# A change to a kernel

A Trainium2 kernel in raw Bass. Each change is traced through the code before it is run; then its result is given, and at the end why.

## The inputs

From the reference program:

~~~python
D_MODEL = 1024
BATCH = 1
SEQ = 1024
DEPTH = 1
DEC_BATCH = 8
DEC_SEQ = 1
PAST_LEN = 2048
PAGE_SIZE = 128
N_HEADS = 8
KV_HEADS = 2
HEADS_PER_GROUP = N_HEADS // KV_HEADS
HEAD_DIM = 64
Q_DIM = N_HEADS * HEAD_DIM
KV_DIM = KV_HEADS * HEAD_DIM
CMP_LEN = 32
CMP_STRIDE = 16
CMP_HID = 2 * HEAD_DIM
SEL_LEN = 64
N_SEL_BLOCKS = 16
WINDOW = 512
Q_BLOCK = 128
GM_GROUPS = 4
GM_CHUNK = 128
GM_DIM = D_MODEL // 2
GM_GROUP_DIM = GM_DIM // GM_GROUPS
D_FF = -(-8 * D_MODEL // (3 * 256)) * 256
PLE_DIM = 256
N_BUCKETS = 32
MAX_DISTANCE = 128
EPS = 1e-6
NEG_INF = -1e30
FORCE_SCORE = 1e6
IN_DIM = Q_DIM + 6 * KV_DIM + 3 * N_HEADS + 2 * GM_DIM + 2 * D_MODEL
kernel_name = 'nsa_gmlp_parallel_hybrid_step'
~~~

The reference program's inputs, by name, type and shape:

~~~text
x_prompt: float32 [1, 1024, 1024]
x_sample: float32 [8, 1, 1024]
cache_cmp_kv: float32 [1, 160, 128, 2, 2, 64]
cache_slc_kv: float32 [1, 160, 128, 2, 2, 64]
state_win_kv: float32 [1, 8, 512, 2, 2, 64]
page_table: int32 [8, 16]
p_prompt: float32 [1, 1, 1024, 256]
p_sample: float32 [1, 8, 1, 256]
rel_bias: float32 [32, 8]
ln_mix_pre: float32 [1, 1024]
w_in: float32 [1, 1024, 4376]
cmp_pe_k: float32 [1, 32, 64]
cmp_w1_k: float32 [1, 2048, 128]
cmp_w2_k: float32 [1, 128, 64]
cmp_pe_v: float32 [1, 32, 64]
cmp_w1_v: float32 [1, 2048, 128]
cmp_w2_v: float32 [1, 128, 64]
gm_ln_g: float32 [1, 512]
gm_ln_b: float32 [1, 512]
gm_ws: float32 [1, 4, 128, 128]
gm_bs: float32 [1, 4, 128]
w_branch_nsa: float32 [1, 512, 1024]
w_branch_gm: float32 [1, 512, 1024]
w_out: float32 [1, 1024, 1024]
ln_mix_post: float32 [1, 1024]
ln_ffn_pre: float32 [1, 1024]
w_ffn_gate: float32 [1, 1024, 2816]
w_ffn_up: float32 [1, 1024, 2816]
w_ffn_down: float32 [1, 2816, 1024]
ln_ffn_post: float32 [1, 1024]
w_ple: float32 [1, 256, 1024]
w_ple_gate: float32 [1, 1024, 1024]
ln_ple_post: float32 [1, 1024]
~~~

## The kernel

This version passes the check below. Parts that the changes do not touch are left out, as marked.

~~~python
import itertools
from contextlib import ExitStack
import concourse.bass as bass
from concourse import mybir
F32 = mybir.dt.float32
F32R = mybir.dt.float32r
I32 = mybir.dt.int32
ALU = mybir.AluOpType
ACT = mybir.ActivationFunctionType
AX = mybir.AxisListType.X
P = 128
D = 1024
T = 1024
B = 8
N = T + B
# ... lines 16 to 25 left out
NCS = 127
NSEL = 33
TOPK = 16
EPS = 1e-6
NEG = -1e30
FORCE = 1e6
Q0, KV0, GATE0, U0, V0, GA0, GB0 = 0, 512, 1280, 1304, 1816, 2328, 3352
GM = 512
OH_CMP, OH_SELF, OH_WIN = 0, NCS, NCS + B
OH_SLC = OH_WIN + 512
OH_ALL = OH_SLC + 2048
def tokens(ap):
    return ap.rearrange("p (n w) -> p n w", n=NT)
def chunks(ap, n):
    return ap.rearrange("p (c t) -> p c t", c=n)
class Core:
    pass
class Stage:
    def __init__(self, k, name):
        self.k, self.name, self.stack, self.mine = k, name, ExitStack(), []
    def __enter__(self):
        self.stack.__enter__()
        return self
    def sems(self, names):
        new = [self.k.nc.alloc_semaphore(f"{self.name}_{n}") for n in names.split()]
        self.mine += new
        return new
    def psum(self, what, shape):
        return self.stack.enter_context(self.k.nc.psum_tensor(f"{self.name}_{what}", shape, F32))
    def block(self):
        return self.stack.enter_context(self.k.nc.Block())
    def __exit__(self, *a):
        self.stack.__exit__(*a)
        self.k.used += self.mine
def build(nc, g, out, scratch, kept):
    with ExitStack() as ctx:
        k = Core()
        k.nc, k.g, k.out, k.scratch, k.kept = nc, g, out, scratch, kept
        def sb(name, shape, dt=F32):
            return ctx.enter_context(nc.sbuf_tensor(name, shape, dt))
        base = -(-nc.sbuf_base // 32) * 32
        sizes = {"X": DC * N, "H": DC * N, "Z": 21360, "W": 2048, "CW": 4096, "E": 5632}
        sb("slab", [P, sum(sizes.values()) + 8])
        start, at = {}, base
        for n, words in sizes.items():
            start[n] = at
            at += 4 * words
        def place(name, region, shape, dt=F32, skip=0):
            return nc.alloc_sbuf_tensor_at(name, shape, dt, offset=start[region] + 4 * skip)
        k.X = place("X", "X", [P, DC, N])
        k.HL = place("HL", "X", [P, DC, N], F32R)
        k.Hr = place("Hr", "H", [P, DC * N])
        k.HH = place("HH", "H", [P, DC, N], F32R)
        k.Z = place("Z", "Z", [P, 21360])
        k.AH = place("AH", "Z", [P, FP, N], F32R)
        k.AL = place("AL", "Z", [P, FP, N], F32R, FP * N)
        k.XL = place("XL", "Z", [P, DC, N], F32R)
        k.W = place("W", "W", [P, 2, DC, P])
        k.CW = place("CW", "CW", [P, 4096])
        k.WS = place("WS", "CW", [P, 2, 2, DC, P], F32R)
        k.E = place("E", "E", [P, 5632])
        k.WB = place("WB", "E", [P, 2, 4, P], F32R, 4 * N)
        k.BH = place("BH", "Z", [P, 4, N], F32R, 8 * N)
        k.OGL = place("OGL", "Z", [P, 4, N], F32R, 13104)
        k.ONL = place("ONL", "Z", [P, 4, N], F32R, 17232)
        k.first_in = ctx.enter_context(nc.semaphore("first_in"))
        k.R1 = sb("R1", [P, N])
        k.ident = sb("ident", [P, P])
        k.ones = sb("ones", [P, P])
        k.gains = sb("gains", [P, 5, DC])
# ... lines 96 to 101 stand in the diff
        k.tiny = sb("tiny", [P, 16])
        k.tiny2 = sb("tiny2", [P, 8])
        k.KCS = sb("KCS", [P, 3, HD], F32R)
        k.KH = place("KH", "W", [P, 2, 2, T], F32R)
        k.KL = place("KL", "W", [P, 2, T], F32R, 4096)
        k.QT = place("QT", "H", [P, 2, 2, 2, P], F32R, 7168)
        k.QZ = sb("QZ", [P, 2, 2, 2, P], F32R)
        k.kvtok = k.Z[:, 0:9 * KV].rearrange("p (t f) -> p t f", f=KV)
        o = 9 * KV
        k.Q = chunks(k.Z[:, o:o + 4 * N], 4)
        k.KT3 = chunks(k.Z[:, o + 3 * N:o + 6 * N], 3)
        o += 4 * N
        k.KT = chunks(k.Z[:, o:o + 2 * N], 2)
        o += 2 * N
        k.OG = chunks(k.Z[:, o:o + 4 * N], 4)
        o += 4 * N
        k.ON = chunks(k.Z[:, o:o + 4 * N], 4)
        k.ONr = k.Z[:, o:o + 4 * N]
        k.XA = chunks(k.Z[:, o - 4 * N:o + 4 * N], 8)
        k.MT = chunks(k.Z[:, 0:8 * N], 8)
        k.MX = chunks(k.Z[:, 8 * N:16 * N], 8)
        k.F = chunks(k.Z[:, 2 * FP * N:(2 * FP + 8) * N], 8)
        k.sq = chunks(k.E[:, 2 * N:4 * N], 2)
        k.ssq = k.E[:, 4 * N:5 * N]
        k.wfull = [ctx.enter_context(nc.semaphore(f"weights_full_{i}")) for i in range(2)]
        k.wcount = [0, 0]
        k.vtok = k.E[:, 0:9 * GM].rearrange("p (t f) -> p t f", f=GM)
        k.KC = k.E[:, 0:9 * P].rearrange("p (b n) -> p b n", b=9)
        k.VC = k.E[:, 9 * P:18 * P].rearrange("p (b n) -> p b n", b=9)
        k.cmp_past = [k.ONr[:, 0:4096], k.Hr[:, 0:4096]]
        k.w1 = k.CW[:].rearrange("p (kv c m) -> p kv c m", kv=2, c=16)
        k.cmp_gathered = [ctx.enter_context(nc.semaphore(f"cmp_gathered_{i}")) for i in range(2)]
        k.w1_in = ctx.enter_context(nc.semaphore("w1_in"))
        k.kv_stored = ctx.enter_context(nc.semaphore("kv_stored"))
        xr = k.X[:].rearrange("p c t -> p (c t)")
        k.past = [x[:, 4096 * i:4096 * (i + 1)] for x in (xr, k.Hr) for i in range(2)]
        k.gathered = [ctx.enter_context(nc.semaphore(f"gathered_{i}")) for i in range(4)]
        k.NB = k.E[:, 2304:4352].rearrange("p (h j) -> p h j", h=H)
        k.BC = k.E[:, 4352:5304].rearrange("p (h m) -> p h m", h=H)
        k.WM = sb("WM", [P, P])
        k.att_in = ctx.enter_context(nc.semaphore("att_in"))
        k.rows_stored = ctx.enter_context(nc.semaphore("rows_stored"))
        k.prompt_in = ctx.enter_context(nc.semaphore("prompt_in"))
        k.used = []
        load_x(k)
        project(k)
        compress(k)
        forget_semaphores(k)
        sample_attention(k)
        prompt_attention(k)
        forget_semaphores(k)
        merge(k)
        out_projection(k)
        ffn(k)
        ple(k)
        store_y(k)
def load_x(k):
    nc, g = k.nc, k.g
    with Stage(k, "load") as st:
        xtok = k.Z[:, 0:9 * D].rearrange("p (t f) -> p t f", f=D)
        ps = st.psum("ps", [P, 3, 1024])
        tb = st.psum("tb", [P, 2, 512])
        x_in = st.sems(" ".join(f"x_in_{t}" for t in range(9)))
        gains_turned, gains_out, near_in, repeated, row_done, row_out, pid_done, eye_in, const_in, ones_set, transposed, copied_even, copied_odd, rel_in, rel_sub, pid_in, pid_mul, squared = st.sems(
            "gains_turned gains_out near_in repeated row_done row_out pid_done eye_in const_in ones_set transposed copied_even copied_odd rel_in rel_sub pid_in pid_mul squared")
        SQ = [k.Hr[:, D * t:D * (t + 1)] for t in range(TT)] + [k.E[:, 0:D]]
        w = g["w_in"]
        pages = k.sel[0:16, 0:B].bitcast(I32)
        sixteenth = k.sel[:, B:B + 1].bitcast(I32)
        far = k.sel[0:32, 16:16 + H]
# ... lines 172 to 275 left out
class SquareSum:
    def __init__(self, k, st):
        self.k = k
        self.go, self.squared, self.summed = st.sems("ssq_go ssq_squared ssq_summed")
# ... lines 280 to 292 left out
def norm_stage(k, name, src, residual=None, onto=None, spill=False, known=False):
    nc = k.nc
    with Stage(k, name) as st:
        ps = st.psum("ps", [P, NT, 512])
        squared, summed, mean, inverse, root, scaled, added_pool, added, spilled = st.sems(
# ... lines 298 to 306 left out
        def _(sp):
            if spill:
                sp.dma_start(k.kept, k.X[:].rearrange("p c t -> p (c t)")).then_inc(spilled, 16)
# ... lines 310 to 364 left out
class NormSplit:
    def __init__(self, k, st, gain, rstd):
        self.k, self.gain, self.rstd = k, gain, rstd
        self.scaled, self.hi_done, self.lo_done = st.sems("h_scaled h_hi h_lo")
# ... lines 369 to 388 left out
class GainSplit:
    def __init__(self, k, st, gain, src):
        self.k, self.gain, self.src = k, gain, src
        self.hi_done, self.lo_done = st.sems("h_hi h_lo")
# ... lines 393 to 412 left out
class RowRoot:
    def __init__(self, k, st, name):
        self.k = k
        self.rs = k.tiny[:, 0:9]
        self.cleared, self.mean, self.inverse, self.rooted = st.sems(" ".join(f"{name}_{x}" for x in ("cleared", "mean", "inverse", "rooted")))
    def clear(self, dve):
        self.k.nc.vector.memset(self.rs[:, TT:TT + 1], 1.0).then_inc(self.cleared, 1)
    def vector(self, dve, ps):
        nc = self.k.nc
        dve.wait_ge(self.cleared, 1)
# ... lines 423 to 451 left out
def project(k):
    nc, g, out, w = k.nc, k.g, k.out, k.g["w_in"]
    NG = 4
    with Stage(k, "proj") as st:
        acc = st.psum("acc", [P, 2, NT, 512])
        tp = st.psum("tp", [P, 2, 512])
        mm_done, acc_free, acted, tr_done, tp_free, hi_done, split_done, split_half, inverse, rooted, spilled, samples_copied = st.sems(
            "mm_done acc_free acted tr_done tp_free hi_done split_done split_half inverse rooted spilled samples_copied")
        gm_in, w_turned, w_masked, stats, norm, v_ready, biased, gated, smp_t, smp, v_stored = st.sems(
            "gm_in w_turned w_masked stats norm v_ready biased gated smp_t smp v_stored")
# ... lines 462 to 496 left out
        def _(sp):
            sp.dma_start(k.kept, k.Z[:, 13104:21360]).then_inc(spilled, 16)
# ... lines 499 to 684 left out
        def _(dve):
# ... lines 686 to 757 left out
            for u in range(at["q", 0], len(users)):
# ... lines 759 to 762 left out
                if users[u] == ("gm", 1):
                    dve.wait_ge(smp_t, 1)
                    for q in range(NG):
                        nc.vector.tensor_scalar(vs[:, q, :], tp[:, 1, q * B:(q + 1) * B], w00[:, q:q + 1], bs[:, q, 0:1],
                                                ALU.mult, ALU.add).then_inc(biased, 1)
                    dve.wait_ge(biased, NG)
# ... lines 769 to 782 left out
        to = k.E[:, 2048 * i:2048 * (i + 1)].rearrange("p (s r d) -> p s r d", s=2, r=16)
# ... lines 784 to 787 left out
def compress(k):
    nc, g = k.nc, k.g
    with Stage(k, "cmp") as st:
# ... lines 791 to 793 left out
        regrouped_k, regrouped_v, w2_in, w2_cleared, pe_copied, tr_done, tp_copied, pre_done, silu_done, kv_done, kv_copied, vc_cleared = st.sems(
# ... lines 795 to 944 left out
def sample_attention(k):
    nc, g = k.nc, k.g
    R = B * H
    with Stage(k, "smp") as st:
# ... lines 949 to 951 left out
        win_in = st.sems(" ".join(f"win_in_{j}" for j in range(4)))
        nb_in, cmp_set, bc_set, edge, keys_hi, keys_lo, keys_lo1, before_in, cleared, placed, qs_placed, q_ready, wide, gate_rows, gp_turned, group_out, scored_cmp, negated, exped_cmp, inverted_cmp, scaled, turned_cmp, turned_out, imp1, imp1_out, imp, imp_out, ranked, spread, mask_out, gates_done, gates_out, new_done, new_out = st.sems(
            "nb_in cmp_set bc_set edge keys_hi keys_lo keys_lo1 before_in cleared placed qs_placed q_ready wide gate_rows gp_turned group_out scored_cmp negated exped_cmp inverted_cmp scaled turned_cmp turned_out "
            "imp1 imp1_out imp imp_out ranked spread mask_out gates_done gates_out new_done new_out")
        win_done, turned, act_copied, dve_copied, self_done, scored, minimum, win_min, exped, selves, totals, pv_done, o_part, o_turned, o_done, zeroed = st.sems(
            "win_done turned act_copied dve_copied self_done scored minimum win_min exped selves totals pv_done o_part o_turned o_done zeroed")
# ... lines 958 to 973 left out
        on = [k.ONr[:, N * i:N * i + 1024] for i in range(4)]
# ... lines 975 to 988 left out
        before = on[1][0:R, 592:856]
# ... lines 990 to 1007 left out
        copied = {"act": act_copied, "dve": dve_copied}
# ... lines 1009 to 1013 left out
        def _(sp):
# ... lines 1015 to 1017 left out
            for b in range(B):
                if b == 4:
                    sp.wait_ge(pv_done, 1)
# ... lines 1021 to 1028 left out
        def _(pool):
            gather_past(k, pool, 3)
            for b in range(4, B):
                pool.wait_ge(pv_done, 1)
# ... lines 1033 to 1038 left out
            pool.wait_ge(pv_done, 2)
# ... lines 1040 to 1051 left out
        def _(pe):
# ... lines 1053 to 1098 left out
            def values(i, x):
# ... lines 1100 to 1108 left out
                if x == 3:
                    last.then_inc(pv_done, 1)
# ... lines 1111 to 1126 left out
            pe.wait_ge(q_ready, 2)
# ... lines 1128 to 1185 left out
        def _(act):
            def copy(dst, src):
                return nc.scalar.activation(dst, src, ACT.Copy)
            def keys_here(i, some):
                for q, j in some:
                    if copier[("keys", i, q, j)][0] == "act":
                        copy_keys(act, copy, act_copied, i, q, j)
            act.wait_ge(cleared, 2)
            for i in range(2):
                own = slice(i * HD, (i + 1) * HD)
                nc.scalar.activation(QM[own, :, 4 * i:4 * i + 4], k.Q[own, :, T:N].rearrange("p c b -> p b c"), ACT.Copy,
                                     scale=-1.0).then_inc(q_ready, 1)
# ... lines 1198 to 1232 left out
        def _(dve):
# ... lines 1234 to 1240 left out
            nc.vector.memset(padded, 0.0).then_inc(cleared, 1)
            nc.vector.memset(GP4, 0.0).then_inc(cleared, 1)
            dve.wait_ge(k.sel_in, 7 * 16)
            dve.wait_ge(cleared, 2)
# ... lines 1245 to 1259 left out
            dve.wait_ge(cleared, 2)
# ... lines 1261 to 1293 left out
            def keys_here(i, some):
                for q, j in some:
                    if copier[("keys", i, q, j)][0] == "dve":
                        copy_keys(dve, nc.vector.tensor_copy, dve_copied, i, q, j)
# ... lines 1298 to 1306 left out
                dve.wait_ge(k.att_in, 32)
                first = k.gtok[:, 0, :].rearrange("p (h r) -> p h r", r=3)[:, :, 0]
                nc.vector.tensor_scalar(first, first, k.tiny2[:, 6:7], None, ALU.mult).then_inc(edge, 1)
                nc.vector.tensor_scalar(k.WM[:], k.WM[:], -1.0, None, ALU.mult).then_inc(edge, 1)
            def selected_minimum(i, q):
                dve.wait_ge(scored, 5 * i + q + 1)
                dve.wait_ge(minimum, 5 * i + q + 1)
                x = sc[:, q, :].rearrange("p (r n) -> p r n", r=4)
                mask = MASK[:, i, :].unsqueeze(1).to_broadcast([P, 4, P])
                nc.vector.tensor_tensor_reduce(out=x, in0=x, in1=mask, scale=1.0, scalar=nm[:, 0:1] if q else selfs[:, 0:1],
                                               op0=ALU.add, op1=ALU.min, accum_out=nm[:, 0:1]).then_inc(minimum, 1)
            for i in range(2):
                keys_here(i, units[i][0:8])
                dve.wait_ge(self_done, i + 1)
                if i:
                    dve.wait_ge(selves, 2)
                nc.vector.tensor_copy(selfs, misc[:, 384:386]).then_inc(minimum, 1)
                for q in range(5):
                    if q < 3:
                        keys_here(i, units[i][8 + 4 * q:12 + 4 * q])
                    if q < 4:
                        selected_minimum(i, q)
                dve.wait_ge(scored, 5 * i + 5)
                nc.vector.tensor_reduce(nm[:, 1:2], sc[:, 4, :], AX, ALU.min).then_inc(win_min, 1)
                dve.wait_ge(win_min, 2 * i + 1)
                nc.vector.tensor_tensor(nm[:, 1:2], nm[:, 1:2], selfs[:, 1:2], ALU.min).then_inc(win_min, 1)
                for x in (4, 0, 1, 2, 3):
                    u = ("p", i, x, 0)
                    dve.wait_ge(turned, uses.index(u) + 1)
                    nc.vector.tensor_copy(PT[:, 4 * x:4 * x + 4], tp[:, uses.index(u) % 2, :]
                                          .rearrange("p (c j h) -> p c j h", c=4, j=4)[:, :, :, 0:H]).then_inc(dve_copied, 1)
                dve.wait_ge(exped, 3 * i + 3)
                dve.wait_ge(selves, 2 * i + 2)
                nc.vector.tensor_reduce(total, lay.rearrange("p (r x) -> p r x", r=2), AX, ALU.add).then_inc(totals, 1)
                dve.wait_ge(totals, 3 * i + 1)
                nc.vector.reciprocal(F, total).then_inc(totals, 1)
                dve.wait_ge(totals, 3 * i + 2)
                nc.vector.tensor_tensor(F, F, gates[:, i, 1:3], ALU.mult).then_inc(totals, 1)
                dve.wait_ge(totals, 3 * i + 3)
                if i:
                    dve.wait_ge(keys_hi, 3)
                    nc.vector.tensor_tensor(k.KL[g1_], k.KT[g1_, :, 0:T], k.KH[g1_, 1].bitcast(F32), ALU.subtract).then_inc(keys_lo1, 1)
                dve.wait_ge(new_out, 1)
                dve.wait_ge(pv_done, i + 1)
                a, b_ = VR[:, i, 0, :], VR[:, i, 1, :]
                nc.vector.scalar_tensor_tensor(out=a, in0=a, scalar=lay[:, 2:3], in1=misc[:, 0:P], op0=ALU.mult, op1=ALU.add).then_inc(o_part, 1)
                nc.vector.scalar_tensor_tensor(out=b_, in0=b_, scalar=lay[:, 5:6], in1=misc[:, P:2 * P], op0=ALU.mult, op1=ALU.add).then_inc(o_part, 1)
                nc.vector.tensor_scalar(OH, misc[:, 2 * P:3 * P], gates[:, i, 0:1], None, ALU.mult).then_inc(o_part, 1)
                dve.wait_ge(o_part, 5 * i + 3)
                nc.vector.scalar_tensor_tensor(out=OH, in0=a, scalar=F[:, 0:1], in1=OH, op0=ALU.mult, op1=ALU.add).then_inc(o_part, 1)
                dve.wait_ge(o_part, 5 * i + 4)
                nc.vector.scalar_tensor_tensor(out=OH, in0=b_, scalar=F[:, 1:2], in1=OH, op0=ALU.mult, op1=ALU.add).then_inc(o_part, 1)
                dve.wait_ge(o_turned, i + 1)
                for gr in range(2):
                    h0 = slice(gr * HD, (gr + 1) * HD)
                    nc.vector.tensor_copy(k.ON[h0, :, T + 4 * i:T + 4 * i + 4],
                                          misc[h0, 0:P].rearrange("p (j x) -> p x j", j=4)[:, 4 * gr:4 * gr + 4, :]).then_inc(o_done, 1)
                if i == 0:
                    attention_constants()
            dve.wait_ge(keys_lo1, 1)
            dve.wait_ge(cmp_set, 7)
            dve.wait_ge(edge, 2)
            dve.wait_ge(o_done, 4)
            dve.wait_ge(gates_out, 2)
            dve.wait_ge(group_out, 1)
def prompt_attention(k):
    nc = k.nc
    S = 8 * TT
    with Stage(k, "att") as st:
        sS = st.psum("slc", [P, 1024])
# ... lines 1377 to 1384 stand in the diff
        QT = k.QT
        small = k.tiny
        nm = [small[:, 0:3], small[:, 3:6]]
        l = [small[:, 6:9], small[:, 9:12], small[:, 12:15]]
        li = [k.tiny2[:, 0:3], k.tiny2[:, 3:6]]
        lo = [k.tiny2[:, 6:7], k.tiny2[:, 7:8]]
        plan, ng, g0, copier = [], [], [], []
        counts = {"act": 0, "dve": 0}
        for small in range(TT // 2):
            for c, t, gr in itertools.product(range(4), (small, TT - 1 - small), range(2)):
                    wb = list(range(max(0, t - 4), t + 1))
                    plan.append((t, c, gr, wb))
                    g0.append(len(copier))
                    ng.append(-(-(t + 1 + len(wb) + 1) // 4))
                    for q in range(ng[-1]):
                        who = "dve" if q == ng[-1] - 1 else "act"
                        counts[who] += 1
                        copier.append((who, counts[who]))
        copied = {"act": act_copied, "dve": dve_copied}
        S0 = [512 * gr if t < 4 else 0 for t, c, gr, wb in plan]
        W0 = [512 * gr if t < 3 else 0 for t, c, gr, wb in plan]
        CMP = [W0[s] + (448 if plan[s][0] < 3 else 640) for s in range(S)]
        def blocks(s):
            t, c, gr, wb = plan[s]
            return [P * j for j in range(t + 1)] + [1024 + P * j for j in range(len(wb))] + [1664]
        def turned(s, j):
            if s % 4 < 3:
                return flat[s % 4][:, j * P:(j + 1) * P]
            return k.kvtok[:, j % 8, (j // 8) * P:(j // 8 + 1) * P]
        def turned_group(s, q, m):
            if s % 4 < 3:
                return flat[s % 4][:, 512 * q:512 * q + m * P].rearrange("p (j n) -> p j n", n=P)
            return k.kvtok[:, 4 * (q % 2):4 * (q % 2) + m, P * (q // 2):P * (q // 2 + 1)]
        def evacuate(s, q):
            m = min(4, len(blocks(s)) - 4 * q)
            bank = (g0[s] + q) % 3
            return turned_group(s, q, m), tp[:, bank, 0:m * P].rearrange("p (j n) -> p j n", n=P)
# ... lines 1422 to 1436 stand in the diff
                _, c, gr, _ = plan[s]
                return k.QT[:, (s // 4) % 2, (s // 2) % 2, gr, :], k.QZ[:, (s // 4) % 2, (s // 2) % 2, gr, :]
            def selected_scores(s):
                t, c, gr, wb = plan[s]
                q, q_own = queries(s)
                if s % 4 == 0:
                    pe.wait_ge(q_ready, 4 * (s // 4) + 4)
                free = s - 1 if S0[s] else s
                if free > 0:
                    pe.wait_ge(exp_s, free)
                w = (t + 1) * P
                for a in range(0, w, 512):
                    e = min(w, a + 512)
                    o = sS[:, S0[s] + a:S0[s] + e]
                    nc.tensor.matmul(o, q, k.KH[:, gr, 0, a:e], start=True, stop=False)
                    last = nc.tensor.matmul(o, q_own, k.KL[:, 0, a:e], start=False, stop=True)
                last.then_inc(scored_s, 1)
            def window_scores(s):
                t, c, gr, wb = plan[s]
                q, q_own = queries(s)
                free = s - 1 if W0[s] else s
                if free > 0:
                    pe.wait_ge(exp_w, free)
                w, k0 = len(wb) * P, wb[0] * P
                for a in range(0, w, 512):
                    e = min(w, a + 512)
                    o = sW[:, W0[s] + a:W0[s] + e]
                    nc.tensor.matmul(o, q, k.KH[:, gr, 1, k0 + a:k0 + e], start=True, stop=False)
                    nc.tensor.matmul(o, q_own, k.KL[:, 1, k0 + a:k0 + e], start=False, stop=True)
                o = sW[:, CMP[s]:CMP[s] + HD]
                nc.tensor.matmul(o, q, k.KCS[:, gr, :], start=True, stop=False)
                nc.tensor.matmul(o, q_own, k.KCS[:, 2, :], start=False, stop=True).then_inc(scored_w, 1)
            def turns(s):
                t, c, gr, wb = plan[s]
                cols = blocks(s)
                for q in range(ng[s]):
                    g = g0[s] + q
                    need = 1 + (4 * q + 3 > t) + (4 * q + 3 > t + len(wb))
                    pe.wait_ge(p_ready, 3 * s + need)
                    if g >= 3:
                        who, n = copier[g - 3]
                        pe.wait_ge(copied[who], n)
                    for j, a in enumerate(cols[4 * q:4 * q + 4]):
                        last = nc.tensor.transpose(tp[:, g % 3, j * P:(j + 1) * P], PR[s % 3][:, a:a + P], k.ident[:])
                    last.then_inc(pt_done, 1)
            def products(p, half):
                t, c, _, wb = plan[2 * p]
                keys = [(b, 384) for b in range(t + 1)] + [(b, 640) for b in wb]
                n = len(keys) + 1
                span = range(0, n // 2) if half == 0 else range(n // 2, n)
                for q in range(span[0] // 4, span[-1] // 4 + 1):
                    who, m = copier[g0[2 * p + 1] + q]
                    pe.wait_ge(copied[who], m)
                if half == 0 and p:
                    pe.wait_ge(o_copied, p)
                for j, gr in [(j, gr) for j in span for gr in range(2)]:
                    o = op[gr * HD:(gr + 1) * HD, 0:P]
                    if j < n - 1:
                        b, f = keys[j]
                        last = nc.tensor.matmul(o, k.kvtok[:, b, f + gr * HD:f + (gr + 1) * HD], turned(2 * p + gr, j),
                                                start=(j == 0), stop=False)
                    else:
                        last = nc.tensor.matmul(o, k.VC[:, 8, gr * HD:(gr + 1) * HD], turned(2 * p + gr, j),
                                                start=False, stop=True)
                if half == 1:
                    last.then_inc(pv_done, 1)
            pe.wait_ge(cleared, 4)
            for s in range(S + 4):
                if s < S:
                    selected_scores(s)
                if 2 <= s < S + 2:
# ... lines 1508 to 1513 left out
        def _(act):
            def selected_exps(s):
                t, c, gr, wb = plan[s]
                if s >= 3:
                    act.wait_ge(pt_done, g0[s - 2])
                pr, b, w = PR[s % 3], s % 2, (t + 1) * P
                act.wait_ge(neg_s, s + 1)
                nc.scalar.activation(pr[:, 0:w], sS[:, S0[s]:S0[s] + w], ACT.Exp, bias=nm[b][:, 0:1], scale=-1.0,
                                     accum_out=l[s % 3][:, 0:1]).then_inc(exp_s, 1)
            def window_exps(s):
                t, c, gr, wb = plan[s]
                pr, b, w = PR[s % 3], s % 2, len(wb) * P
                act.wait_ge(neg_w, 2 * s + 2)
                nc.scalar.activation(pr[:, 1024:1024 + w], sW[:, W0[s]:W0[s] + w], ACT.Exp, bias=nm[b][:, 1:2], scale=-1.0,
                                     accum_out=l[s % 3][:, 1:2])
                nc.scalar.activation(pr[:, 1664:1664 + NCP], sW[:, CMP[s]:CMP[s] + NCP], ACT.Exp, bias=nm[b][:, 2:3], scale=-1.0,
                                     accum_out=l[s % 3][:, 2:3]).then_inc(exp_w, 1)
            def copies(s):
                for q in range(ng[s]):
                    if copier[g0[s] + q][0] == "act":
                        act.wait_ge(pt_done, g0[s] + q + 1)
                        if s >= 4:
                            act.wait_ge(pv_done, s // 2 - 1)
                        dst, src = evacuate(s, q)
                        nc.scalar.activation(dst, src, ACT.Copy).then_inc(act_copied, 1)
            def output(p):
                t, c, _, _ = plan[2 * p]
                act.wait_ge(pv_done, p + 1)
                nc.scalar.activation(k.ON[:, c, t * P:(t + 1) * P], op[:, 0:P], ACT.Copy).then_inc(o_copied, 1)
            act.wait_ge(cleared, 3)
# ... lines 1544 to 1552 left out
        def _(pool):
            for s in range(S):
                t, c, gr, wb = plan[s]
                h = c + 4 * gr
                for j, (a, w, ready) in enumerate(((0, (t + 1) * P, factor_s), (1024, len(wb) * P, factor_w), (1664, NCP, factor_w))):
# ... lines 1558 to 1560 left out
                    nc.gpsimd.tensor_scalar(x, x, li[s % 2][:, j:j + 1], k.gtok[:, t, 3 * h + r:3 * h + r + 1], ALU.mult, ALU.mult).then_inc(p_ready, 1)
        @block.vector
        def _(dve):
            def queries(i):
                t, c = plan[4 * i][0:2]
                q = k.Q[:, c, 0:T].rearrange("p (t n) -> p t n", n=P)[:, t:TT - t:TT - 1 - 2 * t, :]
                if i >= 2:
                    dve.wait_ge(scored_w, 4 * (i - 1))
                for gr in range(2):
                    own = slice(gr * HD, (gr + 1) * HD)
                    nc.vector.tensor_scalar(QT[own, i % 2, :, gr, :], q[own], -1.0, None, ALU.mult).then_inc(q_hi, 1)
                for gr in range(2):
                    own, other = slice(gr * HD, (gr + 1) * HD), slice((1 - gr) * HD, (2 - gr) * HD)
                    dve.wait_ge(q_hi, 2 * i + gr + 1)
                    nc.vector.scalar_tensor_tensor(out=QT[other, i % 2, :, gr, :], in0=q[own], scalar=-1.0,
                                                   in1=QT[own, i % 2, :, gr, :].bitcast(F32), op0=ALU.mult,
                                                   op1=ALU.subtract).then_inc(q_ready, 1)
                    nc.vector.tensor_copy(k.QZ[own, i % 2, :, gr, :], QT[own, i % 2, :, gr, :].bitcast(F32)).then_inc(q_ready, 1)
            done = [0]
            def selected_minima(s):
# ... lines 1581 to 1584 left out
                dve.wait_ge(scored_s, s + 1)
                w, top = (t + 1) * P, 3.0e38
                if w > near:
                    nc.vector.tensor_reduce(nm[b][:, 0:1], sS[:, S0[s]:S0[s] + w - near], AX, ALU.min).then_inc(biased, 1)
                    done[0] += 1
                    dve.wait_ge(biased, done[0])
                    top = nm[b][:, 0:1]
                x = sS[:, S0[s] + w - near:S0[s] + w]
                nc.vector.tensor_tensor_reduce(out=x, in0=x, in1=nb, scale=1.0, scalar=top, op0=ALU.add, op1=ALU.min,
                                               accum_out=nm[b][:, 0:1]).then_inc(neg_s, 1)
            def window_minima(s):
# ... lines 1596 to 1600 left out
                dve.wait_ge(scored_w, s + 1)
                w, top, far = len(wb) * P, 3.0e38, 0
                if len(wb) == 5:
                    x, far = sW[:, 0:P], P
                    nc.vector.tensor_tensor_reduce(out=x, in0=x, in1=k.WM[:], scale=1.0, scalar=top, op0=ALU.add, op1=ALU.min,
                                                   accum_out=nm[b][:, 1:2]).then_inc(biased, 1)
                    done[0] += 1
                if w - near > far:
                    nc.vector.tensor_reduce(lo[b], sW[:, w0 + far:w0 + w - near], AX, ALU.min).then_inc(biased, 1)
# ... lines 1610 to 1612 left out
                nc.vector.tensor_tensor_reduce(out=x, in0=x, in1=k.BC[:, h, a:a + NCP], scale=1.0, scalar=3.0e38, op0=ALU.add,
                                               op1=ALU.min, accum_out=nm[b][:, 2:3]).then_inc(neg_w, 1)
                if w - near > far:
                    dve.wait_ge(biased, done[0])
                    top = lo[b]
                    if far:
                        nc.vector.tensor_tensor(lo[b], lo[b], nm[b][:, 1:2], ALU.min).then_inc(biased, 1)
                        done[0] += 1
                        dve.wait_ge(biased, done[0])
                x = sW[:, w0 + w - near:w0 + w]
                nc.vector.tensor_tensor_reduce(out=x, in0=x, in1=nb, scale=1.0, scalar=top, op0=ALU.add, op1=ALU.min,
                                               accum_out=nm[b][:, 1:2]).then_inc(neg_w, 1)
            def selected_inverse(s):
                dve.wait_ge(exp_s, s + 1)
                if s >= 2:
                    dve.wait_ge(p_ready, 3 * s - 5)
                nc.vector.reciprocal(li[s % 2][:, 0:1], l[s % 3][:, 0:1]).then_inc(factor_s, 1)
            def window_inverses(s):
                dve.wait_ge(exp_w, s + 1)
                if s >= 2:
                    dve.wait_ge(p_ready, 3 * s - 3)
                nc.vector.reciprocal(li[s % 2][:, 1:3], l[s % 3][:, 1:3]).then_inc(factor_w, 1)
            def copies(s):
                for q in range(ng[s]):
                    if copier[g0[s] + q][0] == "dve":
                        dve.wait_ge(pt_done, g0[s] + q + 1)
                        if s >= 4:
                            dve.wait_ge(pv_done, s // 2 - 1)
                        dst, src = evacuate(s, q)
                        nc.vector.tensor_copy(dst, src).then_inc(dve_copied, 1)
            for b in range(3):
                nc.vector.memset(PR[b][:, 1664:1792], 0.0).then_inc(cleared, 1)
            nc.vector.memset(k.QZ[:].bitcast(F32), 0.0).then_inc(cleared, 1)
            dve.wait_ge(cleared, 4)
# ... lines 1647 to 1660 left out
def merge(k):
    nc, g, w = k.nc, k.g, k.g["w_in"]
    with Stage(k, "merge") as st:
        acc = st.psum("acc", [P, 2, NT, 512])
        gates_done, branch_done, scaled, sig, gated, merged, hi_done, split_half, split_done, bw_hi, bw_done, b_hi, b_lo = st.sems(
# ... lines 1666 to 1677 left out
        block = st.block()
        @block.sync
        def _(sp):
            for u, (j, m) in enumerate(tiles):
                if u == 0:
                    continue
                if u > 1:
                    sp.wait_ge(split_done, u)
                sp.dma_start(k.W[:, 0, 0:8, :], weight(w, m * P + (GA0, GB0)[j])).then_inc(k.wfull[0], 16)
                if u > 1:
                    sp.wait_ge(bw_done, u)
                if j == 0:
                    for gr in range(2):
                        sp.dma_start(k.W[gr * HD:(gr + 1) * HD, 1, 0:4, :], nsa[gr][:, :, m * P:(m + 1) * P]).then_inc(k.wfull[1], 16)
                else:
                    sp.dma_start(k.W[:, 1, 0:4, :], weight(g["w_branch_gm"], m * P)).then_inc(k.wfull[1], 16)
            sp.wait_ge(split_done, 16)
            sp.dma_start(k.W[:, 0, 0:8, :], weight(g["w_out"], 0)).then_inc(k.wfull[0], 16)
        @block.tensor
        def _(pe):
            for u, (j, m) in enumerate(tiles):
                if u == 0:
                    pe.wait_ge(split_half, 1)
                    split_tile(k, acc, 0, 0, k.HH, k.HL, 4, more=True, wait=(pe, h.lo_done))
                    pe.wait_ge(split_done, 1)
                    split_tile(k, acc, 0, 0, k.HH, k.HL, DC, first=4, wait=(pe, h.lo_done)).then_inc(gates_done, 1)
                else:
                    pe.wait_ge(split_done, u + 1)
                    pe.wait_ge(scaled, u)
                    split_tile(k, acc, 0, u % 2, k.HH, k.HL, DC).then_inc(gates_done, 1)
                pe.wait_ge(bw_done, u + 1)
                if u:
                    pe.wait_ge(gated, u)
                for c in range(4):
                    if m == 0:
                        pe.wait_ge(b_lo, 4 * (1 - j) + c + 1)
                    for part, src in ((0, k.BH), (0, low[j]), (1, k.BH)):
                        for n in range(NT):
                            last = nc.tensor.matmul(acc[:, 1, n, 0:NW], k.WB[:, part, c, :], src[:, c, n * NW:(n + 1) * NW],
                                                    start=(c == 0 and part == 0 and src is k.BH), stop=(c == 3 and part == 1))
                last.then_inc(branch_done, 1)
        @block.gpsimd
        def _(pool):
            pool.wait_ge(k.first_in, 32)
            for b in range(2):
                c = slice(4 * b, 4 * b + 4)
                nc.gpsimd.tensor_copy(k.WS[:, 0, 0, c, :], first_gate[:, c, :]).then_inc(hi_done, 1)
                pool.wait_ge(hi_done, b + 1)
                nc.gpsimd.tensor_tensor(k.WS[:, 0, 1, c, :], first_gate[:, c, :], k.WS[:, 0, 0, c, :].bitcast(F32),
                                        ALU.subtract).then_inc(split_half if b == 0 else split_done, 1)
            branch = [0]
            for u, (j, m) in enumerate(tiles):
                if u:
                    pool.wait_ge(k.wfull[0], base[0] + 16 * u)
                    if u >= 2:
                        pool.wait_ge(gates_done, u - 1)
                    split_weights(k, pool, 0, u % 2, DC, hi_done, u + 1, split_done)
                    branch[0] += 32 if j == 0 else 16
                    pool.wait_ge(k.wfull[1], base[1] + branch[0])
                    pool.wait_ge(branch_done, u)
                wb = k.W[:, 1, 0:4, :] if u else first_branch
                nc.gpsimd.tensor_copy(k.WB[:, 0], wb).then_inc(bw_hi, 1)
                pool.wait_ge(bw_hi, u + 1)
                nc.gpsimd.tensor_tensor(k.WB[:, 1], wb, k.WB[:, 0].bitcast(F32), ALU.subtract).then_inc(bw_done, 1)
            pool.wait_ge(k.wfull[0], base[0] + 16 * 16)
            pool.wait_ge(gates_done, 15)
            split_weights(k, pool, 0, 0, DC, hi_done, 17, split_done)
        @block.scalar
        def _(act):
            def high(j):
# ... lines 1748 to 1753 stand in the diff
                if u == 8:
                    act.wait_ge(branch_done, 8)
                    high(0)
                act.wait_ge(scaled, u + 1)
                nc.scalar.activation(SA[:, u % 2, :], SA[:, u % 2, :], ACT.Sigmoid).then_inc(sig, 1)
        @block.vector
        def _(dve):
            def lows(j):
                for c in range(4):
# ... lines 1763 to 1768 stand in the diff
                dve.wait_ge(gates_done, u + 1)
                if u >= 2:
                    dve.wait_ge(gated, u - 1)
                nc.vector.tensor_tensor(tokens(SA[:, u % 2, :]), acc[:, 0, :, 0:NW], tokens(k.R1[:]), ALU.mult).then_inc(scaled, 1)
                if u == 8:
                    lows(0)
                dve.wait_ge(sig, u + 1)
                dve.wait_ge(branch_done, u + 1)
                if j == 1:
                    nc.vector.tensor_tensor(tokens(k.MT[:, m, :]), tokens(SA[:, u % 2, :]), acc[:, 1, :, 0:NW], ALU.mult).then_inc(gated, 1)
                else:
                    if m >= 2:
                        dve.wait_ge(merged, m - 1)
                    nc.vector.tensor_tensor(tokens(TM[:, u % 2, :]), tokens(SA[:, u % 2, :]), acc[:, 1, :, 0:NW], ALU.mult).then_inc(gated, 1)
                    dve.wait_ge(gated, u + 1)
                    nc.vector.tensor_tensor(k.MT[:, m, :], k.MT[:, m, :], TM[:, u % 2, :], ALU.add).then_inc(merged, 1)
            dve.wait_ge(merged, 8)
def one(ap, m):
    return tokens(ap[:, bass.ds(m, 1), :].rearrange("p a t -> p (a t)"))
def out_projection(k):
    nc, g = k.nc, k.g
    with Stage(k, "out") as st:
        acc = st.psum("acc", [P, 2, NT, 512])
        mm_done, acc_free, hi_done, split_done, m_hi, m_lo, x_back = st.sems(
            "mm_done acc_free hi_done split_done m_hi m_lo x_back")
        squares = SquareSum(k, st)
        base = list(k.wcount)
        k.wcount[0] += 3 * 16
        k.wcount[1] += 4 * 16
        block = st.block()
        @block.sync
        def _(sp):
            for m in range(1, 8):
                if m >= 3:
                    sp.wait_ge(split_done, m - 2)
                sp.dma_start(k.W[:, m % 2, :, :], weight(g["w_out"], m * P)).then_inc(k.wfull[m % 2], 16)
            sp.wait_ge(m_lo, DC)
            sp.dma_start(k.Z[:, 0:DC * N], k.kept).then_inc(x_back, 16)
            sp.wait_ge(x_back, 16)
        @block.gpsimd
        def _(pool):
            for m in range(1, 8):
                pool.wait_ge(k.wfull[m % 2], base[m % 2] + 16 * ((m + 1) // 2 if m % 2 else m // 2))
                if m >= 2:
                    pool.wait_ge(mm_done, m - 1)
                split_weights(k, pool, m % 2, m % 2, DC, hi_done, m - 1, split_done)
        @block.tensor
        def _(pe):
            for m in range(8):
                if m:
                    pe.wait_ge(split_done, m)
                if m >= 2:
                    pe.wait_ge(acc_free, m - 1)
                split_tile(k, acc, m % 2, m % 2, k.HH, k.HL, DC, wait=(pe, m_lo) if m == 0 else None).then_inc(mm_done, 1)
        @block.scalar
        def _(act):
            for c in range(DC):
                nc.scalar.activation(k.HH[:, c, :], k.MT[:, c, :], ACT.Copy).then_inc(m_hi, 1)
            for m in range(8):
                act.wait_ge(mm_done, m + 1)
                squares.square(act, acc[:, m % 2, :, 0:NW], m, m % 2)
                nc.scalar.activation(tokens(k.MX[:, m, :]), acc[:, m % 2, :, 0:NW], ACT.Copy).then_inc(acc_free, 1)
            act.wait_ge(acc_free, 8)
        @block.vector
        def _(dve):
            for c in range(DC):
                dve.wait_ge(m_hi, c + 1)
                nc.vector.tensor_tensor(k.HL[:, c, :], k.MT[:, c, :], k.HH[:, c, :].bitcast(F32), ALU.subtract).then_inc(m_lo, 1)
            squares.start(dve)
            for m in range(8):
                squares.add(dve, m, m % 2)
            dve.wait_ge(squares.summed, DC + 2)
def ffn(k):
    nc, g = k.nc, k.g
    with Stage(k, "ffn") as st:
        acc = st.psum("acc", [P, 2, NT, 512])
        aux = st.psum("aux", [P, 2, 512])
        gate_done, up_done, silu_done, gated, down_done, acc_free, hi_done, split_done, slot_ok, a_hi, a_lo, x_back, scaled, rescaled, spread, mixed, x_new, squared2, summed2, r_copied, spilled, zeroed = st.sems(
            "gate_done up_done silu_done gated down_done acc_free hi_done split_done slot_ok a_hi a_lo x_back scaled rescaled spread mixed x_new squared2 summed2 r_copied spilled zeroed")
# ... lines 1848 to 1865 left out
        def _(sp):
# ... lines 1867 to 1877 left out
            sp.dma_start(k.X[:].rearrange("p c t -> p (c t)"), k.kept).then_inc(x_back, 16)
            sp.wait_ge(x_back, 16)
# ... lines 1880 to 1956 left out
        def _(act):
# ... lines 1958 to 1966 left out
            act.dma_start(k.kept, k.Z[:, 0:DC * N]).then_inc(spilled, 16)
# ... lines 1968 to 2036 left out
def ple(k):
    nc, g = k.nc, k.g
    with Stage(k, "ple") as st:
        acc = st.psum("acc", [P, 2, NT, 512])
        tp = st.psum("tp", [P, 2, 512])
        p_in, tr_done, tr_copied, gate_done, e_done, sig, gated, hi_done, split_done, slot_ok, spread, mixed, x_new, x_hi, x_lo, scaled = st.sems(
# ... lines 2043 to 2141 left out
def store_y(k):
    nc = k.nc
    with Stage(k, "store") as st:
        ps = st.psum("ps", [P, 2, 2, 1024])
        turned, scaled, summed, stores = st.sems("turned scaled summed stores")
# ... lines 2147 to 2246 left out
def kernel(**inputs):
# ... lines 2248 to 2261 left out
    kept = nc.dram_tensor("kept_x", (128, 8 * 1032), _mybir.dt.float32, kind="Internal").ap()
    build(nc, g, out, scratch, kept)
    r = _run(nc, [arrays], core_ids=[0])
    return tuple(_np.asarray(r.results[0][f"out_{n}"]).reshape(full) for n, _, full in _OUTS)
~~~

## The check

Each version is built for the chip and then run in the instruction-level simulator with its race detector on. The run must end, and the outputs must be finite and agree with the reference within bounds. A version can fail by a data race, a semaphore race, a deadlock, NaN or inf, wrong values, a read of memory that it has not written, or a refusal by the build. The simulator fills memory that was never written with NaN and refuses most reads of bytes that still belong to an earlier tile. The race detector takes semaphore waits and drains, with what follows from them, as order. Queue order serves between TensorE's matmuls and transposes, except in the row-tile case below; on another engine it does not order a compute instruction's write after an earlier compute instruction's read, whatever the distance. It also counts as data races, when nothing orders them, two engines on one PSUM bank and 32-partition quadrant, reads included; two matmuls from different row tiles of one tiling mode into one bank and quadrant; and two Pool instructions in which different Q7 cores both read or both write the same 16 partitions, the cores being counted from each operand's start partition. A wait on an engine's compute instruction covers its earlier compute instructions. Most reads of SBUF or PSUM bytes last written under another tensor's name are refused, padding included.

## Change 1, to the kernel above

~~~diff
--- before.py
+++ after.py
@@ -96,6 +96,7 @@
         k.gtok = sb("gtok", [P, TT, 24])
         k.gfm = sb("gfm", [24, B])
         k.sel = sb("sel", [P, 496])
+        k.x_back = ctx.enter_context(nc.semaphore("x_back"))
         k.sel_in = ctx.enter_context(nc.semaphore("sel_in"))
         k.pid = sb("pid", [P, B], I32)
         k.relb = sb("relb", [33, H])
@@ -1377,8 +1378,8 @@
         sW = st.psum("win", [P, 1024])
         tp = st.psum("tp", [P, 3, 512])
         op = st.psum("op", [P, 512])
-        q_hi, q_ready, scored_s, scored_w, biased, neg_s, neg_w, exp_s, exp_w, factor_s, factor_w, p_ready, pt_done, act_copied, dve_copied, pv_done, o_copied, cleared, x_back = st.sems(
-            "q_hi q_ready scored_s scored_w biased neg_s neg_w exp_s exp_w factor_s factor_w p_ready pt_done act_copied dve_copied pv_done o_copied cleared x_back")
+        q_hi, q_ready, scored_s, scored_w, biased, neg_s, neg_w, exp_s, exp_w, factor_s, factor_w, p_ready, pt_done, act_copied, dve_copied, pv_done, o_copied, cleared = st.sems(
+            "q_hi q_ready scored_s scored_w biased neg_s neg_w exp_s exp_w factor_s factor_w p_ready pt_done act_copied dve_copied pv_done o_copied cleared")
         xr = k.X[:].rearrange("p c t -> p (c t)")
         PR = [k.Hr[:, 0:1792], k.Hr[:, 1792:3584], xr[:, 5920:7712]]
         flat = [xr[:, 4128:5920], k.Hr[:, 3584:5376], k.Hr[:, 5376:7168]]
@@ -1422,15 +1423,15 @@
         block = st.block()
         @block.sync
         def _(sp):
-            sp.dma_start(xr[:, 0:4 * N], k.kept[:, 0:4 * N]).then_inc(x_back, 16)
+            sp.dma_start(xr[:, 0:4 * N], k.kept[:, 0:4 * N]).then_inc(k.x_back, 16)
             sp.dma_start(k.kvtok[:, 0:8, 256:384], weight(k.g["w_in"], GB0)).then_inc(k.first_in, 16)
             sp.dma_start(k.kvtok[:, 0:4, 512:640], weight(k.g["w_branch_gm"], 0)).then_inc(k.first_in, 16)
             sp.wait_ge(k.first_in, 32)
             sp.wait_ge(pv_done, S // 2 - 1)
-            sp.dma_start(xr[:, 4 * N:5 * N], k.kept[:, 4 * N:5 * N]).then_inc(x_back, 16)
+            sp.dma_start(xr[:, 4 * N:5 * N], k.kept[:, 4 * N:5 * N]).then_inc(k.x_back, 16)
             sp.wait_ge(pt_done, g0[S - 1])
-            sp.dma_start(xr[:, 5 * N:8 * N], k.kept[:, 5 * N:8 * N]).then_inc(x_back, 16)
-            sp.wait_ge(x_back, 48)
+            sp.dma_start(xr[:, 5 * N:8 * N], k.kept[:, 5 * N:8 * N]).then_inc(k.x_back, 16)
+            sp.wait_ge(k.x_back, 16)
         @block.tensor
         def _(pe):
             def queries(s):
@@ -1748,6 +1749,8 @@
                 for c in range(4):
                     nc.scalar.activation(k.BH[:, c, :], raw[j][:, c, :], ACT.Copy).then_inc(b_hi, 1)
             for c in range(DC):
+                if c >= 4:
+                    act.wait_ge(k.x_back, 32 if c == 4 else 48)
                 h.scalar(act, c)
             high(1)
             for u, (j, m) in enumerate(tiles):
@@ -1763,6 +1766,8 @@
                     dve.wait_ge(b_hi, 4 * (1 - j) + c + 1)
                     nc.vector.tensor_tensor(low[j][:, c, :], raw[j][:, c, :], k.BH[:, c, :].bitcast(F32), ALU.subtract).then_inc(b_lo, 1)
             for c in range(DC):
+                if c >= 4:
+                    dve.wait_ge(k.x_back, 32 if c == 4 else 48)
                 h.vector(dve, c)
             lows(1)
             for u, (j, m) in enumerate(tiles):
~~~

### Trace

1. The diff, in order.
- Hunk 1 allocates one kernel-wide semaphore, `k.x_back`.
- Hunk 2 drops `x_back` from the `att` stage's `st.sems` lists.
- Hunk 3, sync engine of `prompt_attention`: three DMAs from `k.kept` into `xr[:, 0:4N]`, `xr[:, 4N:5N]` and `xr[:, 5N:8N]` now increment `k.x_back`. The closing wait falls from 48 to 16.
- Hunk 4, ScalarE of `merge`: inside `for c in range(DC)`, a wait on `k.x_back` of 32 at c = 4 and of 48 at c = 5, 6, 7, ahead of `h.scalar(act, c)`.
- Hunk 5, VectorE of `merge`: the same waits ahead of `h.vector(dve, c)`.

2. Names and counts in hunk 2. The unpacked list loses `x_back` at its end, and the string loses the same last word, so both sides still match: 18 names against 18 words. `out_projection` and `ffn` have their own local `x_back` from their own `st.sems`, prefixed with the stage name, so neither touches `k.x_back`.

3. Is `k.x_back` cleared between its increments and the later waits? `Stage.__exit__` adds only `self.mine` to `k.used`. `k.x_back` comes from `ctx.enter_context(nc.semaphore(...))`, so it is not in that list. `forget_semaphores(k)` runs after `prompt_attention`; its body is not printed, but the only list gathered for it in printed code is `k.used`. `k.x_back` first counts in `att`, after the earlier call. The total therefore runs 0, 16, 32, 48 and survives into `merge`. This matters because the third DMA may still be in flight there. The move out of the stage's list is consistent with that.

4. Buffer release in `att`. N = 1032, so 4N = 4128, 5N = 5160 and 8N = 8256. The first DMA fills words 0:4128. The second fills 4128:5160, inside `flat[0]` = 4128:5920. With S = 64, `flat[0]` is last used by s = 60, which is pair 30, and `pv_done` reaches 31 after pair 30. The line `sp.wait_ge(pv_done, S // 2 - 1)` waits for 31, so the second DMA is safe.
The third fills 5160:8256, covering the rest of `flat[0]` and `PR[2]` = 5920:7712. `PR[2]` is last used by s = 62. `sp.wait_ge(pt_done, g0[S - 1])` covers every transpose through s = 62. Those release waits are unaltered.

5. Which bytes does `merge` read? `k.X` is [P, 8, N], so chunk c is words cN:(c+1)N. Chunks 0..3 need DMA 1, chunk 4 needs DMA 2, and chunks 5..7 need DMA 3. The intended thresholds are 16, 32 and 48, which fit the order of issue. The bodies of `h.scalar` and `h.vector` are left out; the chunk argument shows the intent.

6. Can the waits hang? All three DMAs are issued before SP leaves the `att` block, and each adds 16, so 48 is reached without help from `merge`. No cycle forms. The 48 waits are sound as well: they need every increment.

7. What does `sp.wait_ge(k.x_back, 16)` establish? The SP sequence is: DMA 1 (+16 on `k.x_back`), two `k.first_in` DMAs, `wait_ge(k.first_in, 32)`, `wait_ge(pv_done, 31)`, DMA 2 (+16), `wait_ge(pt_done, g0[63])`, DMA 3 (+16), then the wait for 16. Nothing between DMA 1 and DMA 2 waits on `k.x_back`.
Does `first_in` at 32 prove that DMA 1 landed? Those are later DMAs on the same SP queue. The Trainium skill, in its DMA page, states that completion is not FIFO per issuing engine, so one DMA's full count says nothing about an earlier one. `pv_done` and `pt_done` come from TensorE work on `k.KH`, `PR` and `turned`, none of which reads `xr[:, 0:4N]` or waits for DMA 1. DMA 1 is therefore unordered with DMA 2 and DMA 3.

8. Values at that wait. Up to three DMAs are outstanding on one semaphore, 48 in all. A count of 16 can come from DMA 1 alone, from DMA 2 alone, from DMA 3 alone, or from parts of several engines' +1 writes. The same DMA page warns of exactly this for two in-flight DMAs that share one semaphore. The wait is thus one that different increments can meet. In the unchanged code, 48 was the total of all three, so only one set of increments could satisfy it.

9. The 32 waits in `merge`, at c = 4. DMA 2 and DMA 3 can both be in flight: SP waited for `pt_done` between them, not for DMA 2. Thirty-two may be DMA 1 + DMA 3, with chunk 4 not landed. The fault of step 8 recurs on ScalarE and VectorE. Its data consequence is a possible read of chunk 4 beside DMA 2's write, and of chunks 0..3 beside DMA 1's write.

10. Do other uses show that this split is harmless? `k.wfull[m % 2]` in `out_projection` issues a slot's next DMA only after `split_done` for the previous use of that slot, and that follows a wait on the previous fill, so each wait asks for the whole outstanding total. `k.first_in` is waited at 32 with exactly 32 issued. Neither resembles 16 out of 48.

11. Practical timing favours DMA 1: it is issued at the start of the stage and a whole attention pass separates it from DMA 2. The values would most likely be correct in a run. Timing is not an order, and the detector takes only waits and drains with what follows from them.

12. Weighing. Space, names, release waits and totals hold. The faults are the wait for 16 at the end of `att` and the waits for 32 in `merge`, each of which different DMAs' increments can meet. The semaphore ambiguity stands in the code on every schedule and is met in `att`, before any read in `merge` that could become a data race. The forecast is a semaphore race on `k.x_back`, with a data race on `k.X` as the second possibility.

Verdict before the run: it fails with a semaphore race (chance of passing: 7 in 100).

### Result

The version failed with a semaphore race.

~~~text
SemaphoreRace: Activation (I-11511) waits for semaphore $101 x_back >= 32, which can be met by SP (I-4601) (incremented it to 32) and also by SP (I-4603) (incremented it to 48): on hardware the wait may pass after either.
~~~

## Trying a fix

Step 9 found it: the message's Activation I-11511 is the 32 wait at c = 4; SP I-4601 and I-4603 are the second and third DMAs, counting to 32 and 48. Each DMA needs its own semaphore, which also mends VectorE's 32 and SP's 16 without serialising SP.

~~~diff
--- before.py
+++ after.py
@@ -97,5 +97,5 @@
         k.gfm = sb("gfm", [24, B])
         k.sel = sb("sel", [P, 496])
-        k.x_back = ctx.enter_context(nc.semaphore("x_back"))
+        k.x_back = [ctx.enter_context(nc.semaphore(f"x_back_{i}")) for i in range(3)]
         k.sel_in = ctx.enter_context(nc.semaphore("sel_in"))
         k.pid = sb("pid", [P, B], I32)
@@ -1424,13 +1424,13 @@
         @block.sync
         def _(sp):
-            sp.dma_start(xr[:, 0:4 * N], k.kept[:, 0:4 * N]).then_inc(k.x_back, 16)
+            sp.dma_start(xr[:, 0:4 * N], k.kept[:, 0:4 * N]).then_inc(k.x_back[0], 16)
             sp.dma_start(k.kvtok[:, 0:8, 256:384], weight(k.g["w_in"], GB0)).then_inc(k.first_in, 16)
             sp.dma_start(k.kvtok[:, 0:4, 512:640], weight(k.g["w_branch_gm"], 0)).then_inc(k.first_in, 16)
             sp.wait_ge(k.first_in, 32)
             sp.wait_ge(pv_done, S // 2 - 1)
-            sp.dma_start(xr[:, 4 * N:5 * N], k.kept[:, 4 * N:5 * N]).then_inc(k.x_back, 16)
+            sp.dma_start(xr[:, 4 * N:5 * N], k.kept[:, 4 * N:5 * N]).then_inc(k.x_back[1], 16)
             sp.wait_ge(pt_done, g0[S - 1])
-            sp.dma_start(xr[:, 5 * N:8 * N], k.kept[:, 5 * N:8 * N]).then_inc(k.x_back, 16)
-            sp.wait_ge(k.x_back, 16)
+            sp.dma_start(xr[:, 5 * N:8 * N], k.kept[:, 5 * N:8 * N]).then_inc(k.x_back[2], 16)
+            sp.wait_ge(k.x_back[0], 16)
         @block.tensor
         def _(pe):
@@ -1751,5 +1751,5 @@
             for c in range(DC):
                 if c >= 4:
-                    act.wait_ge(k.x_back, 32 if c == 4 else 48)
+                    act.wait_ge(k.x_back[1 if c == 4 else 2], 16)
                 h.scalar(act, c)
             high(1)
@@ -1768,5 +1768,5 @@
             for c in range(DC):
                 if c >= 4:
-                    dve.wait_ge(k.x_back, 32 if c == 4 else 48)
+                    dve.wait_ge(k.x_back[1 if c == 4 else 2], 16)
                 h.vector(dve, c)
             lows(1)
~~~

Each semaphore receives 16 in all from one DMA, so a wait for 16 can be met by that DMA alone. Chunks 0 to 3 are covered before `att` ends, chunk 4 by the second DMA and chunks 5 to 7 by the third. The patch holds two more kernel-wide semaphores, and the total in use is not printed. A left-out access to `k.X` in `merge` that bypasses these waits could still race. Both risks look small. Chance of passing: 87 in 100.

The patched version passed the check.

The patched version passes, though it was not run on a chip. The patch cures the fault: one DMA feeds each semaphore, and SP and `merge` still wait piecewise, so no overlap is given up. It costs two more semaphores than the failing version. A semaphore for each DMA is enough rather than needed: by the rule below, a wait on SP for the second DMA's count before the third is issued would also mend the wait that the message names, though that was not run. The run bears out the forecast as a whole. It does not show that VectorE's wait or SP's 16 needed mending, since no run tested those hunks alone.

## Why change 1 failed

The deciding rule is that of counted waits: an increment that a wait does not count is safe when it is ordered after the wait, or after the increments that the wait did count. The last load's increment is ordered after neither, because `sp.wait_ge(pt_done, g0[S - 1])` orders its issue after transposes and not after the load before it.

Before the change, the closing wait in `att` asked for the full total, which left no uncounted increment.

A chip is exposed too: the Trainium skill's DMA page reports stale data on trn2 from in-flight DMAs sharing a semaphore. Stale chunk 4 here was not run.

The trace in hindsight. The forecast of a semaphore race was right. Step 9 decided it: "Thirty-two may be DMA 1 + DMA 3, with chunk 4 not landed".

Step 12 is not borne out where it says the ambiguity "is met in `att`", if that means the place where the run fails: the message names Activation in `merge`, not SP's wait for 16. Step 7 is too broad in taking a later DMA's full count to say nothing about an earlier one. The Trainium skill's DMA page gives that for a later DMA on fewer engines, and says that an engine's increment lands after its earlier writes. The `k.first_in` wait may therefore cover DMA 1, if those loads use all of its engines; `weight` is not printed, so the 16 stays open. Steps 8, 9 and 12 lean on the same point where they let other DMAs meet the 16 or expose chunks 0..3. By the same statement, if the second and third DMAs use the same engines, the third's full count would cover chunk 4; the 32 is then met too early by increments of both DMAs from some engines, while another engine's part of chunk 4 is still outstanding.

Step 9's possible reads beside DMA writes stay not run. Steps 3 and 5 rested partly on the unprinted `forget_semaphores`, `h.scalar` and `h.vector`.

In the patched version each wait on an element of `k.x_back` asks for that semaphore's full total of 16.

To carry over. When a full-count wait on a semaphore shared by several DMAs is split into smaller thresholds, check for each threshold whether every increment that it does not count is ordered after the wait, or after the increments that it does count; a DMA whose increment is ordered after neither needs its own semaphore, or an order that puts its issue after one of them.
